# Two modulated layers with attention, convolution and product-key expert mixing

A Trainium2 kernel in raw Bass, and a series of changes to it. Each change is traced through the code, then its result is given.

The kernel runs two layers over 384 tokens, the first with attention and the second with a convolution, and follows each with a product-key expert stage. Weight blocks stream through a ring of four slots: the sync queue loads `raw`, the scalar engine converts to `w_hi` two blocks ahead, GpSimd forms the remainder `w_lo`, and the tensor engine multiplies both parts. In the expert stage 128 U blocks pass through `project` and a Gelu into `a_dram`; 96 of them are interleaved with the gate-table products of `with_table`, and a sweep over 128 V blocks follows. The vector engine reduces modulation vectors in groups of four blocks, through `sums`, into `mod`. Counting semaphores such as `hi_ready`, `lo_ready`, `block_done`, `proj_taken` and `mod_summed` order the engines and every reuse of a slot.

## The inputs

The reference program's inputs, by name, type and shape:

~~~text
x_prompt: float32 [1, 128, 1024]
x_sample: float32 [1, 256, 1024]
c: float32 [1, 1024]
cache_k: float32 [1, 1, 128, 2, 64]
cache_v: float32 [1, 1, 128, 2, 64]
c_ctx: float32 [1024]
mod_w: float32 [2, 1024, 6144]
mod_b: float32 [2, 6144]
norm_mix_g: float32 [2, 1024]
norm_ffn_g: float32 [2, 1024]
w_in: float32 [1, 1024, 1280]
attn_sink: float32 [1, 8]
w_pool: float32 [1, 4, 128, 128]
pool_scale: float32 [1, 512]
w_out: float32 [1, 1024, 1024]
conv_w1: float32 [1, 1024, 2048]
conv_b1: float32 [1, 2048]
conv_dw: float32 [1, 31, 1024]
conv_dw_b: float32 [1, 1024]
conv_ln_g: float32 [1, 1024]
conv_ln_b: float32 [1, 1024]
conv_w2: float32 [1, 1024, 1024]
conv_b2: float32 [1, 1024]
peer_wq: float32 [2, 1024, 2048]
peer_keys: float32 [2, 8, 2, 128, 128]
peer_u: float32 [2, 16384, 1024]
peer_v: float32 [2, 16384, 1024]
final_norm_g: float32 [1024]
~~~

## The kernel

This version passes the check below. Parts that the changes do not touch are left out, as marked.

~~~python
from contextlib import ExitStack
import concourse.bass as bass
from concourse import mybir
import numpy as np
ALU = mybir.AluOpType
ACT = mybir.ActivationFunctionType
AX = mybir.AxisListType
F32 = mybir.dt.float32
F32R = mybir.dt.float32r
BF16 = mybir.dt.bfloat16
U32 = mybir.dt.uint32
P = 128
D = 1024
KC = D // P
CTX = 128
LAT = 256
T = CTX + LAT
NT = T // P
DEPTH = 2
EPS = 1e-6
NEG = -1e30
GRID_W = 64
HEAD_DIM = 64
N_HEADS = 8
PAIRS = N_HEADS // 2
SCALE = HEAD_DIM ** -0.5
WINDOW = 128
PAST = 128
POOL_SIZES = (2, 4, 8, 16)
NG = len(POOL_SIZES)
PAD = max(POOL_SIZES) // 2
POOL_W = PAD + CTX + PAD + LAT + PAD
CONV_WIDTH = 31
CPAD = CONV_WIDTH // 2
CONV_IN = CPAD + CTX + CPAD + LAT + CPAD
CONV_OUT = CONV_IN - 2 * CPAD
N_KEYS = 128
PEER_HEADS = 8
HS = 2 * PEER_HEADS
TOPK = 16
LOWEST = -3.0e38
TOK = 4
CHUNK = 32
NCHUNK = T // CHUNK
GBLOCKS = T // TOK
TAIL = 4
UBLOCKS = N_KEYS - GBLOCKS - TAIL
EXP_AT = UBLOCKS - 8
QUAD = 4
HOTS = 4
SETS = CHUNK // TOK
WORK = 16600
RING = 4
LEAD = 2
MOD_BLOCKS = DEPTH * 6 * KC
MSLOTS = 4
MOD_EARLY = 5 * KC
MOD_FIRST = 2 * KC
MOD_ROUNDS = (MOD_BLOCKS - MOD_EARLY) // MSLOTS
SEGMENTS = [("in", 10), ("out", 8), ("wq0", HS), ("u0", N_KEYS), ("v0", N_KEYS),
            ("w1", 16), ("w2", 8), ("wq1", HS), ("u1", N_KEYS), ("v1", N_KEYS)]
M0, R0 = {}, {}
_m = _r = 0
for _name, _count in SEGMENTS:
    M0[_name], R0[_name] = _m, _r
    _m += _count
    _r += 0 if _name[0] == "v" else _count
BLOCKS = _m
SEGS = ((0, 0, CTX), (1, CTX, LAT))
def since(engine, semaphore, count):
    if isinstance(count, int) and count <= 0:
        return
    engine.wait_ge(semaphore, count)
def rounds(engine, count, body, peel=False):
    if peel:
        body(0)
    with engine.Fori(int(peel), count) as i:
        body(i)
def constants():
# ... lines 80 to 96 left out
    for g, w in enumerate(POOL_SIZES):
        for _, start, n in SEGS:
            s = np.arange(n)
            count = np.clip(s + (w - w // 2), 0, n) - np.clip(s - w // 2, 0, n)
            inv[:, g, start:start + n] = (np.float32(1.0) / count.astype(np.float32))[None, :]
    return {
        "c_cos": np.cos(ang).astype(np.float32), "c_sin": np.sin(ang).astype(np.float32), "c_turn": turn,
        "c_ident": np.eye(P, dtype=np.float32), "c_mask": mask, "c_inv": inv,
    }
def build(nc, io):
    ctx = ExitStack()
    with ctx:
        def sb(name, shape, dt=F32):
            return ctx.enter_context(nc.sbuf_tensor(name, shape, dt))
        def sem(name):
            return ctx.enter_context(nc.semaphore(name))
# ... lines 113 to 122 left out
        hots = sb("hots", [P, HOTS * D])
        sums = sb("sums", [P, MSLOTS, 2])
        keys = sb("keys", [P, HS, N_KEYS])
        mod = sb("mod", [P, MOD_BLOCKS, 2])
# ... lines 127 to 142 left out
        ps = ctx.enter_context(nc.psum_tensor("ps", [P, 8, 512], F32))
        PROJ = 0
        ACC = 2
        oh2 = hots[:, 0:D].bitcast(BF16).rearrange("p (b q k) -> p b q k", b=HOTS, k=P)
        oh1 = hots[:, D:4 * D].bitcast(BF16).rearrange("p (b a q k) -> p b a q k", b=HOTS, a=3, k=P)
        mod_w = hots[:, :].rearrange("p (s d) -> p s d", s=MSLOTS)
        c_all = keys[:, :, :].rearrange("p a k -> p (a k)").rearrange("p (g d) -> p g d", g=2)
        unread = ga[:, :, :].rearrange("p a t -> p (a t)")[:, 0:D].bitcast(BF16).rearrange("p (g d) -> p g d", g=2)
        place = [0]
        def region(*shape, at=None):
            if at is not None:
                place[0] = at
            n = int(np.prod(shape))
            v = work[:, place[0]:place[0] + n]
            place[0] += n
            assert place[0] <= WORK, place[0]
            names = "abcd"[:len(shape)]
            return v if len(shape) == 1 else v.rearrange(
                f"p ({' '.join(names)}) -> p {' '.join(names)}", **dict(zip(names, shape)))
# ... lines 162 to 207 left out
        c_loaded = sem("c_loaded")
        mod_raw = [sem(f"mod_raw{j}") for j in range(MSLOTS)]
        raw_ready = [sem(f"raw_ready{j}") for j in range(RING)]
        consts_ready = sem("consts_ready")
# ... lines 212 to 214 left out
        mod_summed = sem("mod_summed")
        mod_ready = sem("mod_ready")
        scales_ready = sem("scales_ready")
        hi_ready = sem("hi_ready")
# ... lines 219 to 270 left out
        a_dram = nc.dram_tensor("a_dram", (N_KEYS, P, T), F32).ap()
        g_dram = nc.dram_tensor("g_dram", (NCHUNK, P, N_KEYS * CHUNK), F32).ap()
        g_quads = g_dram.rearrange("c p (q i t) -> p q c (i t)", i=QUAD, t=CHUNK)
        def one(ap, n):
            return ap[bass.ds(n, 1)].rearrange("a p n -> (a p) n")
        def mod_col(layer, part, k, group):
            return mod[:, (layer * 6 + part) * KC + k, group:group + 1]
        NORMS = [(l, w) for l in range(DEPTH) for w in range(2)]
# ... lines 279 to 284 left out
        ]
        block = ctx.enter_context(nc.Block())
        @block.sync
        def _(sp):
            def conditioning():
                sp.dma_start(c_all, io["c"]).then_inc(c_loaded, 16)
            def mod_load(n):
                if n >= MSLOTS:
                    sp.wait_ge(mod_summed, 2 * (n - MSLOTS + 1))
                sp.dma_start(mod_w[:, n % MSLOTS, :], one(io["mod_w"], n)).then_inc(mod_raw[n % MSLOTS], 16)
            def load(name, n, m_mod):
                sp.dma_start(raw[:, m_mod % RING, :], one(io[name], n)).then_inc(raw_ready[m_mod % RING], 16)
            def stream(name, first, count, body):
                m0 = M0[name] + first
                if count == body:
                    for j in range(body):
                        sp.wait_ge(lo_ready, m0 + j - RING + 1)
                        load(name, first + j, m0 + j)
                    return
                with sp.Fori(0, count // body) as i:
                    for j in range(body):
                        sp.wait_ge(lo_ready, i * body + (m0 + j - RING + 1))
                        load(name, i * body + (first + j), m0 + j)
            def mod_load_late(k):
                sp.dma_start(mod_w[:, k, :], one(io["mod_w"], MOD_EARLY + k)).then_inc(mod_raw[k], 16)
# ... lines 310 to 341 left out
            for layer in range(DEPTH):
# ... lines 343 to 355 left out
                if layer == 0:
                    sp.wait_ge(s_done, HS)
                    conditioning()
                    for k in range(MSLOTS):
                        mod_load_late(k)
                def beside(i, j, more):
# ... lines 362 to 366 left out
                    if more or j < 4:
                        sp.wait_ge(w_ready, i * 8 + (layer * N_KEYS + j + 1))
                        sp.dma_start(a_in[:, j % 4, :], one(a_dram, i * 8 + (j + 4))).then_inc(a_loaded[j % 4], 16)
                    if more and j % 4 == 3:
                        s = j // 4
                        sp.dma_start(g_in[:, s].unsqueeze(1),
                                     g_quads[:, bass.ds(i * 2 + (s + 2), 1)]).then_inc(g_loaded[s], 16)
                if layer == 0:
                    for j in range(8):
                        beside(0, j, True)
                    with sp.Fori(1, MOD_ROUNDS) as i:
                        for j in range(8):
                            beside(i, j, True)
                            if j % 2:
                                sp.wait_ge(mod_summed, i * 8 + (2 * MOD_EARLY - 8 + j + 1))
                                sp.dma_start(mod_w[:, j // 2, :], one(io["mod_w"], i * MSLOTS + (MOD_EARLY + j // 2))
                                             ).then_inc(mod_raw[j // 2], 16)
                with sp.Fori(0 if layer else MOD_ROUNDS, N_KEYS // 8 - 1) as i:
                    for j in range(8):
                        beside(i, j, True)
                for j in range(8):
                    if j < 8 - RING or after:
                        beside(N_KEYS // 8 - 1, j, False)
                if layer == 0:
                    sp.wait_ge(mod_summed, 2 * MOD_BLOCKS)
# ... lines 392 to 397 left out
            sp.wait_ge(state_out, 32)
        @block.gpsimd
        def _(pool):
            nc.gpsimd.iota(iota_b[:, :], pattern=[[1, P]], base=0, channel_multiplier=0,
# ... lines 402 to 404 left out
            def low(m, j):
                pool.wait_ge(hi_ready, m + 1)
                nc.gpsimd.tensor_tensor(w_lo[:, j % RING, :], raw[:, j % RING, :],
                                        w_hi[:, j % RING, :].bitcast(F32), ALU.subtract).then_inc(lo_ready, 1)
# ... lines 409 to 411 left out
            for m in range(BLOCKS // 8 * 8, BLOCKS):
                low(m, m)
        @block.scalar
        def _(act):
            order = [0]
            def settle(ins):
                order[0] += 1
                ins.then_inc(act_order, 1)
                act.wait_ge(act_order, order[0])
            def high(i, step, m, wait_free=True):
                count = i * (16 * step // RING) + 16 * (m // RING + 1)
                act.wait_ge(raw_ready[m % RING], count)
                if wait_free:
                    act.wait_ge(block_done, i * step + (m - RING + 1))
                nc.scalar.activation(w_hi[:, m % RING, :], raw[:, m % RING, :], ACT.Copy).then_inc(hi_ready, 1)
            def ahead(i, step, m):
                if m + LEAD < BLOCKS:
                    high(i, step, m + LEAD, wait_free=m + LEAD >= RING)
            def projected(i, step, m):
                act.wait_ge(block_done, i * step + (m + 1))
            def by_group(out_of, in_of, scale_of, bias_of=None):
                for g, start, n in SEGS:
                    last = nc.scalar.activation(out_of(start, n), in_of(start, n), ACT.Identity,
                                                scale=scale_of(g), bias=bias_of(g) if bias_of else 0.0)
                return last
            def conditioning(n):
                act.wait_ge(c_loaded, 16 * n)
                nc.scalar.activation(c_all, c_all, ACT.Silu).then_inc(c_ready, 1)
            conditioning(1)
            roots = [0]
            def normalise(n):
                roots[0] += 1
                act.wait_ge(var_ready, roots[0])
                nc.scalar.activation(stat[:, 1, 0:T], stat[:, 0, 0:T], ACT.Sqrt).then_inc(std_ready, 1)
                if n == 0:
                    for m in range(LEAD):
                        high(0, 0, m, wait_free=False)
                act.wait_ge(xn_ready, n + 1)
                if n == 2 * DEPTH:
                    for k in range(KC):
                        last = nc.scalar.activation(hf[:, k, :], hf[:, k, :], ACT.Identity,
                                                    scale=gains[:, n, k:k + 1])
                    last.then_inc(out_ready, 1)
                    return
                act.wait_ge(scales_ready, min(n, 2) + 1)
                layer, which = NORMS[n]
                for k in range(KC):
                    last = by_group(lambda s, c: hf[:, k, s:s + c], lambda s, c: hf[:, k, s:s + c],
                                    lambda g: scales[:, n, k, g:g + 1],
                                    lambda g: mod_col(layer, 3 * which, k, g))
                settle(last)
            def high_operand():
                nc.scalar.activation(h_hi[:, :, :], hf[:, :, :], ACT.Copy).then_inc(hi_part, 1)
            def gated(name, layer, part):
                m0 = M0[name]
                act.wait_ge(mod_ready, [MOD_EARLY - 2 * KC, MOD_BLOCKS][layer] // MSLOTS)
                with act.Fori(0, 2) as i:
                    for j in range(4):
                        ahead(i, 4, m0 + j)
                        projected(i, 4, m0 + j)
                        for g, start, n in SEGS:
                            k = i * 4 + j
# ... lines 474 to 500 left out
                def transposed(n):
                    act.wait_ge(pt_done, n + 1)
                    if n >= 1:
                        act.wait_ge(att_done, n)
                    nc.scalar.activation(p_t, ps[:, 6:8, :].rearrange("p a b -> p (a b)")[:, 0:CTX + 2 * T],
                                         ACT.Copy).then_inc(pt_copied, 1)
                def pair(c):
                    act.wait_ge(att_done, 2 * c + 2)
                    nc.scalar.activation(hf[:, c, :], ps[:, PROJ + c % 2, 0:T], ACT.Copy).then_inc(att_taken, 1)
# ... lines 510 to 534 left out
            def convolution():
                def gates(i):
                    for j in range(4):
# ... lines 538 to 541 left out
                        if j % 2 == 0:
                            since(act, glu_out, i * 2)
                            nc.scalar.activation(glu[:, s, 0, :], src, ACT.Sigmoid,
                                                 bias=b1[:, bass.ds(i * 2 + (KC + s), 1)]).then_inc(proj_taken, 1)
                        else:
                            nc.scalar.activation(glu[:, s, 1, :], src, ACT.Identity,
                                                 bias=b1[:, bass.ds(i * 2 + s, 1)]).then_inc(proj_taken, 1)
                rounds(act, 4, gates, peel=True)
                roots[0] += 1
                act.wait_ge(var_ready, roots[0])
# ... lines 552 to 561 left out
            def scores(layer):
                m0, r0 = M0[f"wq{layer}"], R0[f"wq{layer}"]
                for j in range(4 if layer else 0):
                    act.wait_ge(a_stored[j], 16 * (N_KEYS // 4))
                if layer == 0:
                    act.wait_ge(state_out, 32)
                def queries(i):
                    def query(j):
                        ahead(i, 4, m0 + j)
                        projected(i, 4, m0 + j)
                        if j == 0:
                            since(act, s_done, i * 4 + layer * HS)
                        nc.scalar.activation(ga[:, j, :], ps[:, PROJ + (r0 + j) % 2, 0:T],
                                             ACT.Copy).then_inc(proj_taken, 1)
                    def take(j):
                        act.wait_ge(s_done, i * 4 + (layer * HS + j + 1))
                        nc.scalar.activation(
                            s_all[:, :, bass.ds(i * 4 + j, 1), :].rearrange("p n a k -> p n (a k)"),
                            ps[:, ACC + j, 0:T].rearrange("p (n k) -> p n k", n=NT), ACT.Copy).then_inc(s_taken, 1)
                    query(0)
                    query(1)
                    take(0)
                    query(2)
                    take(1)
                    query(3)
                    take(2)
                    take(3)
                rounds(act, HS // 4, queries, peel=layer == 0)
            def gelu(layer, i, step, m, r, count):
                j = count % 4
                projected(i, step, m)
                since(act, a_stored[j], i * (4 * step) + 16 * (layer * N_KEYS // 4 + count // 4))
                nc.scalar.activation(ga[:, j, :], ps[:, PROJ + r % 2, 0:T], ACT.Gelu).then_inc(proj_taken, 1)
                act.wait_ge(proj_taken, i * step + (r + 1))
                act.dma_start(one(a_dram, i * step + count), ga[:, j, :]).then_inc(a_stored[j], 16)
            def experts(layer):
                m0, r0 = M0[f"u{layer}"], R0[f"u{layer}"]
                def plain(i, first=0):
                    for j in range(first, first + 4):
                        ahead(i, 4, m0 + j)
                        gelu(layer, i, 4, m0 + j, r0 + j, j)
                rounds(act, EXP_AT // 4, plain, peel=layer == 0)
                act.wait_ge(top_ready, layer + 1)
                nc.scalar.activation(sel[:, 3], sel[:, 0], ACT.Exp).then_inc(exp_done, 1)
                rounds(act, (UBLOCKS - EXP_AT) // 4, lambda i: plain(i, EXP_AT))
                def with_table(i):
                    for j in range(2 * SETS):
                        b = UBLOCKS + j
                        ahead(i, 2 * SETS, m0 + b)
                        gelu(layer, i, 2 * SETS, m0 + b, r0 + b, b)
                        s = j // SETS
                        if j % SETS == 0:
                            since(act, g_stored[s], i * 16 + layer * 16 * (NCHUNK // 2))
                        act.wait_ge(g_done, i * (2 * SETS) + (layer * GBLOCKS + j + 1))
                        tok = (j % SETS) * TOK
                        nc.scalar.activation(
                            stage[:, s, :, tok:tok + TOK].rearrange("p k t -> p t k"),
                            ps[:, ACC + j % HOTS, :].rearrange("p (t k) -> p t k", k=N_KEYS), ACT.Copy).then_inc(g_taken, 1)
                        if j % SETS == SETS - 1:
                            act.wait_ge(g_taken, i * (2 * SETS) + (layer * GBLOCKS + j + 1))
                            act.dma_start(one(g_dram, i * 2 + s),
                                          stage[:, s].rearrange("p k t -> p (k t)")).then_inc(g_stored[s], 16)
                rounds(act, GBLOCKS // (2 * SETS), with_table, peel=layer == 0)
                plain(0, UBLOCKS + GBLOCKS)
                v0 = M0[f"v{layer}"]
                def sweep(i, j, more=True):
                    act.wait_ge(block_done, i * 8 + (v0 + j - 1))
                    act.wait_ge(w_ready, i * 8 + (layer * N_KEYS + j + 1))
                    nc.scalar.activation(g_hi[:, j % 2, :], wf[:, j % 2, :], ACT.Copy).then_inc(whi_ready, 1)
                    if more:
                        high(i, 8, v0 + j + LEAD)
                if layer == 0:
                    for j in range(8):
                        sweep(0, j)
                    conditioning(2)
                with act.Fori(1 - layer, N_KEYS // 8 - 1) as i:
                    for j in range(8):
                        sweep(i, j)
                for j in range(8):
                    sweep(N_KEYS // 8 - 1, j, more=layer == 0 or j + LEAD < 8)
                act.wait_ge(block_done, v0 + N_KEYS)
                for t in range(NT):
                    last = nc.scalar.activation(y_nat[:, t, :], ps[:, ACC + 2 * t:ACC + 2 * t + 2, :].rearrange(
                        "p a b -> p (a b)"), ACT.Copy)
                last.then_inc(y_copied, 1)
                if layer == 0:
                    act.wait_ge(mod_ready, 6 * KC // MSLOTS)
                for k in range(KC):
                    act.wait_ge(yt_done, layer * KC + k + 1)
                    last = by_group(lambda s, c: y_gated[:, k, s:s + c], lambda s, c: ps[:, PROJ + k % 2, s:s + c],
                                    lambda g: mod_col(layer, 5, k, g))
                    last.then_inc(yt_taken, 1)
            for layer in range(DEPTH):
                normalise(2 * layer)
                high_operand()
                [attention, convolution][layer]()
                normalise(2 * layer + 1)
                high_operand()
                scores(layer)
                experts(layer)
            normalise(2 * DEPTH)
        @block.vector
        def _(dve):
            order = [0]
            def settle(ins):
                order[0] += 1
                ins.then_inc(dve_order, 1)
                dve.wait_ge(dve_order, order[0])
            tt = nc.vector.tensor_tensor
            ts = nc.vector.tensor_scalar
            stt = nc.vector.scalar_tensor_tensor
            def broad(ap, shape, *axes):
                for a in axes:
                    ap = ap.unsqueeze(a)
                return ap.broadcast_to(shape)
            nc.vector.memset(ones[:, :], 1.0).then_inc(consts_ready, 1)
            nc.vector.memset(u_pad, 0.0).then_inc(pads_ready, 1)
            dve.wait_ge(first_loaded, 3 * 16)
            def mod_group(i, step, block, k, g):
                if k == 0 and g == 0:
                    since(dve, mod_ready, i * (step // MSLOTS) + block // MSLOTS)
                if g == 0:
                    dve.wait_ge(mod_raw[k], i * (16 * step // MSLOTS) + 16 * (block // MSLOTS + 1))
                since(dve, mod_summed, i * (2 * step) + (2 * (block + k) + g - 1))
                nc.vector.tensor_tensor_reduce(unread[:, g, :], mod_w[:, k, :], c_all[:, g, :], 1.0, 0.0,
                                               ALU.mult, ALU.add, accum_out=sums[:, k, g:g + 1]).then_inc(mod_summed, 1)
            def mod_bias(i, step, block):
                dve.wait_ge(mod_summed, i * (2 * step) + (2 * (block + MSLOTS)))
                at = bass.ds(i * step + block, MSLOTS)
                tt(mod[:, at, :], sums[:, :, :], broad(mod_b[:, at], [P, MSLOTS, 2], 2), ALU.add).then_inc(mod_ready, 1)
            def mod_four(i):
                for k in range(MSLOTS):
                    for g in range(2):
                        mod_group(i, MSLOTS, 0, k, g)
                mod_bias(i, MSLOTS, 0)
            def mod_scales(norms):
                for n in norms:
                    layer, which = NORMS[n]
                    at = (layer * 6 + 3 * which + 1) * KC
                    last = stt(scales[:, n], mod[:, at:at + KC, :], 1.0, broad(gains[:, n, :], [P, KC, 2], 2),
                               ALU.add, ALU.mult)
                last.then_inc(scales_ready, 1)
            def inverse_root(n, width):
                v, r, t = (stat[:, s, 0:width] for s in (0, 2, 3))
                dve.wait_ge(std_ready, n + 1)
                settle(nc.vector.reciprocal(r, stat[:, 1, 0:width]))
                settle(tt(t, r, r, ALU.mult))
                settle(tt(t, t, v, ALU.mult))
                settle(ts(t, t, -0.5, 1.5, ALU.mult, ALU.add))
                settle(tt(r, r, t, ALU.mult))
            roots = [0]
            def normalise(n):
                tt(hf[:, :, :], x[:, :, :], x[:, :, :], ALU.mult).then_inc(sq_ready, 1)
                dve.wait_ge(stat_ready, n + 1)
                ts(stat[:, 0, 0:T], ps[:, ACC, 0:T], 1.0 / D, EPS, ALU.mult, ALU.add).then_inc(var_ready, 1)
                inverse_root(roots[0], T)
                roots[0] += 1
                tt(hf[:, :, :], x[:, :, :], broad(stat[:, 2, 0:T], [P, KC, T], 1), ALU.mult).then_inc(xn_ready, 1)
                if n == 0:
                    dve.wait_ge(c_ready, 1)
                    rounds(dve, MOD_FIRST // MSLOTS, mod_four, peel=True)
                    dve.wait_ge(mod_ready, MOD_FIRST // MSLOTS)
                    mod_scales([0])
            parts = [0]
            def low_operand():
                parts[0] += 1
                dve.wait_ge(hi_part, parts[0])
                tt(h_lo[:, :, :], hf[:, :, :], h_hi[:, :, :].bitcast(F32), ALU.subtract).then_inc(operand_ready, 1)
            def residual(name):
                for k in range(KC):
                    dve.wait_ge(proj_taken, R0[name] + k + 1)
                    last = tt(x[:, k, :], x[:, k, :], hf[:, k, :], ALU.add)
                settle(last)
            def attention():
                with dve.Fori(MOD_FIRST // MSLOTS, (MOD_EARLY - 8) // MSLOTS) as i:
                    mod_four(i)
                dve.wait_ge(small_loaded, 16 * len(small))
# ... lines 739 to 776 left out
                def back(n):
                    b = n % 2
                    dve.wait_ge(exp_ready, n + 1)
                    settle(tt(sm[:, b, 4, :], sm[:, b, 2, :], sm[:, b, 3, :], ALU.add))
                    settle(nc.vector.reciprocal(sm[:, b, 4, :], sm[:, b, 4, :]))
                    start = 0
                    for piece, width in enumerate((CTX, T, T)):
                        part = logits[:, b, start:start + width]
                        last = ts(part, part, sm[:, b, 4, piece:piece + 1], None, ALU.mult)
                        start += width
                    last.then_inc(p_ready, 1)
# ... lines 788 to 792 left out
                low_operand()
                with dve.Fori((MOD_EARLY - 8) // MSLOTS, MOD_EARLY // MSLOTS) as i:
                    mod_four(i)
                dve.wait_ge(mod_ready, MOD_EARLY // MSLOTS)
                mod_scales([1])
                residual("out")
# ... lines 799 to 910 left out
            def one_hots(layer):
                base = layer * GBLOCKS
                def table_rows(i):
                    for j in range(2 * SETS):
                        b = j % HOTS
                        since(dve, g_done, i * (2 * SETS) + (base + j - HOTS + 1))
                        for q in range(TOK):
                            tok = bass.ds(i * (2 * CHUNK) + (j * TOK + q), 1)
                            ts(oh2[:, b, q, :], iota_b[:, :], col_key[:, 1, tok], None, ALU.is_equal)
                            for part in range(3):
                                last = ts(oh1[:, b, part, q, :], iota_b[:, :], col_key[:, 0, tok],
                                          col_g[:, part, tok], ALU.is_equal, ALU.mult)
                        last.then_inc(hot_ready, 1)
                rounds(dve, GBLOCKS // (2 * SETS), table_rows, peel=layer == 0)
            def sweep(layer):
                base = layer * N_KEYS
                def eight(i, mods):
                    for j in range(8):
                        dve.wait_ge(a_loaded[j % 4], i * 32 + (16 * (base // 4 + j // 4 + 1)))
                        if j % 4 == 0:
                            dve.wait_ge(g_loaded[j // 4], i * 16 + 16 * (base // 8 + 1))
                        tt(wf[:, j % 2, :].rearrange("p (c t) -> p c t", t=CHUNK),
                           a_in[:, j % 4, :].rearrange("p (c t) -> p c t", t=CHUNK),
                           g_in[:, j // 4, :, (j % 4) * CHUNK:(j % 4 + 1) * CHUNK], ALU.mult).then_inc(w_ready, 1)
                        if mods:
                            mod_group(i, MSLOTS, MOD_EARLY - MSLOTS, j // 2, j % 2)
                        dve.wait_ge(whi_ready, i * 8 + (base + j + 1))
                        tt(g_lo[:, j % 2, :], wf[:, j % 2, :], g_hi[:, j % 2, :].bitcast(F32),
                           ALU.subtract).then_inc(wlo_ready, 1)
                    if mods:
                        mod_bias(i, MSLOTS, MOD_EARLY - MSLOTS)
                if layer == 0:
                    eight(0, False)
                    dve.wait_ge(c_ready, 2)
                    for j in range(4):
                        dve.wait_ge(a_stored[j], 16 * (N_KEYS // 4))
                    with dve.Fori(1, MOD_ROUNDS + 1) as i:
                        eight(i, True)
                with dve.Fori(0 if layer else MOD_ROUNDS + 1, N_KEYS // 8) as i:
                    eight(i, False)
                if layer == 0:
                    dve.wait_ge(mod_ready, MOD_BLOCKS // MSLOTS)
                    at = (6 + 2) * KC
                    settle(tt(gb2[:, :, :], mod[:, at:at + KC, :], broad(cvecs[:, 3, :], [P, KC, 2], 2), ALU.mult))
                    mod_scales([2, 3])
                for k in range(KC):
                    dve.wait_ge(yt_taken, layer * KC + k + 1)
                    last = tt(x[:, k, :], x[:, k, :], y_gated[:, k, :], ALU.add)
                settle(last)
# ... lines 960 to 968 left out
            normalise(2 * DEPTH)
        @block.tensor
        def _(pe):
            mm = nc.tensor.matmul
            pe.wait_ge(consts_ready, 1)
            operands = [0]
            def operand():
                operands[0] += 1
                pe.wait_ge(operand_ready, operands[0])
            def project(i, step, m, r):
                pe.wait_ge(lo_ready, i * step + (m + 1))
                if r >= 2:
                    pe.wait_ge(proj_taken, i * step + (r - 1))
                out, s = ps[:, PROJ + r % 2, 0:T], m % RING
                for k in range(KC):
                    cols = slice(k * P, (k + 1) * P)
                    mm(out, w_hi[:, s, cols], h_hi[:, k, :], start=k == 0, stop=False)
                    mm(out, w_hi[:, s, cols], h_lo[:, k, :], start=False, stop=False)
                    last = mm(out, w_lo[:, s, cols], h_hi[:, k, :], start=False, stop=k == KC - 1)
                last.then_inc(block_done, 1)
            def column_sums(n):
                pe.wait_ge(sq_ready, n + 1)
                for k in range(KC):
                    last = mm(ps[:, ACC, 0:T], ones[:, :], hf[:, k, :], start=k == 0, stop=k == KC - 1)
                last.then_inc(stat_ready, 1)
            def attention():
                for c in range(9):
                    project(0, 0, M0["in"] + c, R0["in"] + c)
                m, r = M0["in"] + 9, R0["in"] + 9
                pe.wait_ge(lo_ready, m + 1)
                pe.wait_ge(proj_taken, r - 1)
                for t in range(NT):
                    out = ps[:, PROJ + r % 2, t * P:(t + 1) * P]
                    rows = slice(t * P, (t + 1) * P)
                    for k in range(KC):
                        cols = slice(k * P, (k + 1) * P)
                        mm(out, h_hi[:, k, rows], w_hi[:, m % RING, cols], start=k == 0, stop=False)
                        mm(out, h_hi[:, k, rows], w_lo[:, m % RING, cols], start=False, stop=False)
                        last = mm(out, h_lo[:, k, rows], w_hi[:, m % RING, cols], start=False, stop=k == KC - 1)
                last.then_inc(block_done, 1)
                pe.wait_ge(small_loaded, 16 * len(small))
# ... lines 1010 to 1029 left out
                def values_of(n):
# ... lines 1031 to 1040 left out
                    pe.wait_ge(pt_copied, n + 1)
                    if kv == 0 and c >= 2:
                        pe.wait_ge(att_taken, c - 1)
                    lat = (cache_v[:, rows], v_nat[:, 1, rows], v_nat[:, 2, rows])
# ... lines 1045 to 1062 left out
                with pe.Fori(0, 2) as i:
                    for j in range(4):
                        project(i, 4, M0["out"] + j, R0["out"] + j)
            def convolution():
                with pe.Fori(0, 4) as i:
                    for j in range(4):
                        project(i, 4, M0["w1"] + j, R0["w1"] + j)
                for n, src in enumerate((conv, conv_sq)):
                    pe.wait_ge(conv_ready, n + 1)
# ... lines 1072 to 1075 left out
                with pe.Fori(0, 2) as i:
                    for j in range(4):
                        project(i, 4, M0["w2"] + j, R0["w2"] + j)
            def scores(layer):
                m0, r0 = M0[f"wq{layer}"], R0[f"wq{layer}"]
                pe.wait_ge(keys_loaded, 16 * (layer + 1))
                def queries(i):
                    def score(j):
                        pe.wait_ge(proj_taken, i * 4 + (r0 + j + 1))
                        if j == 0:
                            since(pe, s_taken, i * 4 + layer * HS)
                        for t in range(NT):
                            last = mm(ps[:, ACC + j, t * P:(t + 1) * P], ga[:, j, t * P:(t + 1) * P],
                                      keys[:, bass.ds(i * 4 + j, 1), :].rearrange("p a k -> p (a k)"),
                                      start=True, stop=True)
                        last.then_inc(s_done, 1)
                    project(i, 4, m0, r0)
                    for j in range(1, 4):
                        project(i, 4, m0 + j, r0 + j)
                        score(j - 1)
                    score(3)
                rounds(pe, HS // 4, queries, peel=layer == 0)
            def experts(layer):
                m0, r0 = M0[f"u{layer}"], R0[f"u{layer}"]
                with pe.Fori(0, UBLOCKS // 4) as i:
                    for j in range(4):
                        project(i, 4, m0 + j, r0 + j)
                pe.wait_ge(sel_ready, layer + 1)
                for a, s in enumerate((1, 2, 3)):
                    for t in range(NT):
                        last = nc.tensor.transpose(ps[:, ACC + a, t * P:(t + 1) * P], sel[:, s, t, :], ident[:, :])
                last.then_inc(cols_done, 1)
                def with_table(i):
                    for j in range(2 * SETS):
                        project(i, 2 * SETS, m0 + UBLOCKS + j, r0 + UBLOCKS + j)
                        b = j % HOTS
                        base = layer * GBLOCKS + j
                        pe.wait_ge(hot_ready, i * (2 * SETS) + (base + 1))
                        since(pe, g_taken, i * (2 * SETS) + (base - HOTS + 1))
                        for q in range(TOK):
                            for part in range(3):
                                last = mm(ps[:, ACC + b, q * P:(q + 1) * P], oh2[:, b, q, :], oh1[:, b, part, q, :],
                                          start=part == 0, stop=part == 2)
                        last.then_inc(g_done, 1)
                rounds(pe, GBLOCKS // (2 * SETS), with_table, peel=layer == 0)
                for j in range(UBLOCKS + GBLOCKS, N_KEYS):
                    project(0, 0, m0 + j, r0 + j)
                pe.wait_ge(g_taken, (layer + 1) * GBLOCKS)
                v0 = M0[f"v{layer}"]
                def block_of(i, j, first=False, final=False):
                    s, b = (v0 + j) % RING, j % 2
                    pe.wait_ge(lo_ready, i * 8 + (v0 + j + 1))
                    pe.wait_ge(wlo_ready, i * 8 + (layer * N_KEYS + j + 1))
                    for t in range(NT):
                        rows = slice(t * P, (t + 1) * P)
                        for w, v, begins, ends in ((g_hi, w_hi, True, False), (g_hi, w_lo, False, False),
                                                   (g_lo, w_hi, False, True)):
                            for half in range(2):
                                last = mm(ps[:, ACC + 2 * t + half, :], w[:, b, rows],
                                          v[:, s, half * 512:(half + 1) * 512],
                                          start=first and begins, stop=final and ends)
                    last.then_inc(block_done, 1)
                for j in range(8):
                    block_of(0, j, first=j == 0)
                with pe.Fori(1, N_KEYS // 8 - 1) as i:
                    for j in range(8):
                        block_of(i, j)
                for j in range(8):
                    block_of(N_KEYS // 8 - 1, j, final=j == 7)
                pe.wait_ge(y_copied, layer + 1)
                for k in range(KC):
                    if layer or k >= 2:
                        pe.wait_ge(yt_taken, layer * KC + k - 1)
                    for t in range(NT):
                        last = nc.tensor.transpose(ps[:, PROJ + k % 2, t * P:(t + 1) * P],
                                                   y_nat[:, t, k * P:(k + 1) * P], ident[:, :])
                    last.then_inc(yt_done, 1)
# ... lines 1153 to 1161 left out
def laid_out(i):
    def chunks(w):
        rows, cols = w.shape
        return w.reshape(KC, P, cols // P, P).transpose(2, 1, 0, 3).reshape(cols // P, P, rows)
    def columns(v):
        return np.moveaxis(v.reshape(v.shape[:-1] + (KC, P)), -1, 0)
# ... lines 1168 to 1176 left out
    a = {
        "x": x.T.reshape(KC, P, T).transpose(1, 0, 2),
        "c": np.tile(np.stack([i["c_ctx"], i["c"][0]])[None], (P, 1, 1)),
        "mod_b": columns(i["mod_b"].reshape(DEPTH, 6, D)).reshape(P, MOD_BLOCKS),
        "gains": columns(gains),
        "sink": np.tile(i["attn_sink"][0][None, :], (P, 1)),
# ... lines 1183 to 1199 left out
OUTS = {"y": (P, KC, T), "state_k": (P, CTX), "state_v": (CTX, P)}
def kernel(**inputs):
    import concourse.bacc as bacc
    from concourse.bass_utils import run_bass_kernel_spmd
    arrays = laid_out({n: np.asarray(v) for n, v in inputs.items()})
    nc = bacc.Bacc("TRN2", target_bir_lowering=False, num_devices=1)
    io = {n: nc.dram_tensor(f"in_{n}", a.shape, mybir.dt.from_np(a.dtype), kind="ExternalInput").ap()
          for n, a in arrays.items()}
    for n, shape in OUTS.items():
        io[n] = nc.dram_tensor(f"out_{n}", shape, F32, kind="ExternalOutput").ap()
# ... lines 1210 to 1217 left out
~~~

## The check

Each version is built for the chip and then run in the instruction-level simulator with its race detector on. The run must end, and the outputs must be finite and agree with the reference within bounds. A version can fail by a data race (a PSUM bank conflict among them), a semaphore race, a deadlock, NaN or inf, wrong values, a read of memory that it has not written, or a refusal by the build. The simulator fills memory that was never written with NaN and refuses most reads of bytes that still belong to an earlier tile.

## Change 1, to the kernel above

~~~diff
--- before.py
+++ after.py
@@ -596,14 +596,14 @@
                 act.dma_start(one(a_dram, i * step + count), ga[:, j, :]).then_inc(a_stored[j], 16)
             def experts(layer):
                 m0, r0 = M0[f"u{layer}"], R0[f"u{layer}"]
-                def plain(i, first=0):
-                    for j in range(first, first + 4):
+                def plain(i, first=0, count=4):
+                    for j in range(first, first + count):
                         ahead(i, 4, m0 + j)
                         gelu(layer, i, 4, m0 + j, r0 + j, j)
-                rounds(act, EXP_AT // 4, plain, peel=layer == 0)
+                rounds(act, UBLOCKS // 4, plain, peel=layer == 0)
+                plain(0, UBLOCKS // 4 * 4, UBLOCKS % 4)
                 act.wait_ge(top_ready, layer + 1)
                 nc.scalar.activation(sel[:, 3], sel[:, 0], ACT.Exp).then_inc(exp_done, 1)
-                rounds(act, (UBLOCKS - EXP_AT) // 4, lambda i: plain(i, EXP_AT))
                 def with_table(i):
                     for j in range(2 * SETS):
                         b = UBLOCKS + j
~~~

The change moves the `Exp` activation on `sel` behind all `UBLOCKS` plain blocks and gives `plain` a `count` argument for a remainder. Two things are to be checked: whether every plain block can complete on the scalar and tensor engines before `exp_done` is raised, and whether the calls of `plain` cover each block below `UBLOCKS` exactly once, keeping `proj_taken` and `a_stored` in step.

`UBLOCKS` is 128 - 96 - 4 = 28, so `rounds(act, UBLOCKS // 4, plain, peel=layer == 0)` makes seven trips of four. Each block waits for `raw_ready`, `block_done`, `proj_taken` and, except for the first four of layer 0, `a_stored`. On the other side the tensor engine issues `pe.Fori(0, UBLOCKS // 4)`, also 28 `project` calls, before `pe.wait_ge(sel_ready, layer + 1)`. `project` waits for `lo_ready`, which follows `hi_ready` from `ahead` two blocks earlier, and for `proj_taken` at `r - 1`, raised by the scalar engine's own query copies and Gelus. None of these waits needs `exp_done`, so all 28 blocks finish and the scalar engine arrives at `top_ready`.

`UBLOCKS % 4` is 0, so `plain(0, 28, 0)` iterates over `range(28, 28)` and emits nothing. Trip `i` takes blocks 4i to 4i + 3, each once. In layer 0, slot `j` waits for 16 · i, its `i` earlier stores, and `proj_taken` is awaited at `i * step + (r + 1)`. `with_table` starts at block 28 with 16 · (28 // 4) = 112, the seven stores that each slot has received.

Verdict: it passes the check.

Result: the version passed the check.

## Change 2, to the kernel above

~~~diff
--- before.py
+++ after.py
@@ -443,9 +443,6 @@
                 roots[0] += 1
                 act.wait_ge(var_ready, roots[0])
                 nc.scalar.activation(stat[:, 1, 0:T], stat[:, 0, 0:T], ACT.Sqrt).then_inc(std_ready, 1)
-                if n == 0:
-                    for m in range(LEAD):
-                        high(0, 0, m, wait_free=False)
                 act.wait_ge(xn_ready, n + 1)
                 if n == 2 * DEPTH:
                     for k in range(KC):
~~~

The change removes from the scalar engine's `normalise` the loop that calls `high` for the first `LEAD` weight blocks when `n == 0`. Two things are to be checked: whether every block's slot of `w_hi` is written before `low` and `project` read it, and whether a `hi_ready` count of `m + 1` means that block `m` has been converted.

The deleted loop issued `high(0, 0, m, wait_free=False)` for `m` 0 and 1, filling slots 0 and 1 of `w_hi`. `ahead` converts block `m + LEAD`, so its call for block 0 converts block 2 into slot 2. The next block of slot 0 is block 4, and its `high` waits for `block_done` at 4 - 4 + 1 = 1, which `project` raises only after reading slot 0. Slot 0 therefore cannot be filled before block 0 is used.

`hi_ready` carries a count and no block number. `low` for block 0 waits `pool.wait_ge(hi_ready, m + 1)`, that is 1, and the conversion of block 2 supplies that 1. GpSimd then subtracts `w_hi[:, j % RING, :]` with `j` 0, a slot that nothing has written.

The count is a second fault: one increment per block, less two, leaves 584 of `BLOCKS` = 586, so `low` for the last two blocks could not pass. Block 0 stands first in the ring, so the read of unwritten `w_hi` is met first.

Verdict: it reads memory that it has not written, or goes out of bounds.

Result: the version read memory that it had not written, or went out of bounds.

~~~text
RuntimeError: Attempt to read data for sbuf tensor w_hi (id: 11) accessed memory that's uninitialized
~~~

## Change 3, on top of change 1

~~~diff
--- before.py
+++ after.py
@@ -43,9 +43,8 @@
 CHUNK = 32
 NCHUNK = T // CHUNK
 GBLOCKS = T // TOK
-TAIL = 4
+TAIL = 2
 UBLOCKS = N_KEYS - GBLOCKS - TAIL
-EXP_AT = UBLOCKS - 8
 QUAD = 4
 HOTS = 4
 SETS = CHUNK // TOK
@@ -622,7 +621,7 @@
                             act.dma_start(one(g_dram, i * 2 + s),
                                           stage[:, s].rearrange("p k t -> p (k t)")).then_inc(g_stored[s], 16)
                 rounds(act, GBLOCKS // (2 * SETS), with_table, peel=layer == 0)
-                plain(0, UBLOCKS + GBLOCKS)
+                plain(0, UBLOCKS + GBLOCKS, TAIL)
                 v0 = M0[f"v{layer}"]
                 def sweep(i, j, more=True):
                     act.wait_ge(block_done, i * 8 + (v0 + j - 1))
@@ -1100,6 +1099,8 @@
                 with pe.Fori(0, UBLOCKS // 4) as i:
                     for j in range(4):
                         project(i, 4, m0 + j, r0 + j)
+                for j in range(UBLOCKS // 4 * 4, UBLOCKS):
+                    project(0, 0, m0 + j, r0 + j)
                 pe.wait_ge(sel_ready, layer + 1)
                 for a, s in enumerate((1, 2, 3)):
                     for t in range(NT):
~~~

The change sets `TAIL` to 2, drops `EXP_AT`, passes `TAIL` to the last `plain` call and adds a tensor-engine loop for the leftover U blocks. Two things are to be checked: whether scalar and tensor engines process the same U blocks in the same order before, in and after `with_table`, and whether the `a_stored` and `raw_ready` thresholds fit block numbers starting at the new `UBLOCKS`.

`UBLOCKS` becomes 128 - 96 - 2 = 30. Before `Exp` the scalar engine takes 7 · 4 = 28 blocks and then `plain(0, 28, 2)`, blocks 28 and 29. Before `sel_ready` the tensor engine projects 28 blocks and then `range(28, 30)`. Both then run `with_table` for six trips of sixteen, blocks 30 to 125. `plain(0, 126, 2)` meets `range(126, 128)`. Order and number agree, so every `block_done` and `proj_taken` wait has its producer, and no block needed before `Exp` lies behind the `sel_ready` wait.

`gelu` takes slot `count % 4`. Block 30 uses slot 2 and in layer 0 waits for 16 · (30 // 4) = 112, the seven stores of blocks 2 to 26. A trip adds 64, four stores per slot. Block 126 waits for 16 · 31 = 496, the 31 stores of blocks 2 to 122. For `raw_ready`, `ahead` at U block 30 of layer 0 has `m` = 34 + 30 and converts 66: slot 2, threshold 16 · 17 = 272, the seventeenth load there.

Verdict: it passes the check.

Result: the version passed the check.
